# A change to a kernel

A Trainium2 kernel in raw Bass. Each change is traced through the code before it is run; then its result is given, and at the end why.

## The inputs

From the reference program:

~~~python
D_MODEL = 2048
BATCH = 1
SEQ = 256
DEPTH = 1
GRID_W = 64
MIX_WIDTH = D_MODEL
NA_WIDTH = D_MODEL // 4
NA_HEAD_DIM = 64
NA_HEADS = NA_WIDTH // NA_HEAD_DIM
NA_WIN_ROWS = 8
NA_WIN_COLS = 16
RW_WIDTH = 3 * D_MODEL // 8
RW_HEAD_DIM = 64
RW_HEADS = RW_WIDTH // RW_HEAD_DIM
DECAY_LORA = 64
ICLR_LORA = 64
GATE_LORA = 128
RET_WIDTH = MIX_WIDTH - NA_WIDTH - RW_WIDTH
RET_HEAD_DIM = 128
RET_HEADS = RET_WIDTH // RET_HEAD_DIM
RET_CHUNK = 128
NA_IN_COLS = 3 * NA_WIDTH
RW_IN_COLS = 3 * RW_WIDTH + 2 * DECAY_LORA + 2 * ICLR_LORA + GATE_LORA
RET_IN_COLS = 4 * RET_WIDTH
IN_COLS = NA_IN_COLS + RW_IN_COLS + RET_IN_COLS
D_FF = 4 * D_MODEL
NORM_EPS = 1e-6
LNX_EPS = 64e-5
kernel_name = 'hybrid_natten_rwkv7_retention_encoder'
_drawn_inputs = setup_inputs
def setup_inputs(seed: int = 0) -> dict:
    key = jax.random.key(seed)
    ks = jax.random.split(key, 24)
    f32 = jnp.float32
    def nrm(k, shape, scale):
        return jax.random.normal(k, shape, f32) * scale
    def gain(k, shape, base=1.0):
        return base + 0.05 * jax.random.normal(k, shape, f32)
    return {
        'x': nrm(ks[0], (BATCH, SEQ, D_MODEL), 1.0),
        'pre_mix_g': gain(ks[1], (DEPTH, D_MODEL)),
        'w_in': nrm(ks[2], (DEPTH, D_MODEL, IN_COLS), D_MODEL ** -0.5),
        'na_rpb': nrm(ks[3], (DEPTH, NA_HEADS, 2 * NA_WIN_ROWS - 1, 2 * NA_WIN_COLS - 1), 0.5),
        'rw_mu_prev': jax.random.uniform(ks[4], (DEPTH, RW_IN_COLS), f32, 0.0, 0.5),
        'rw_mu_next': jax.random.uniform(ks[5], (DEPTH, RW_IN_COLS), f32, 0.0, 0.5),
        'rw_w0': jax.random.uniform(ks[6], (DEPTH, 2, RW_WIDTH), f32, -4.0, 1.0),
        'rw_w2': nrm(ks[7], (DEPTH, 2, DECAY_LORA, RW_WIDTH), 0.5 * DECAY_LORA ** -0.5),
        'rw_a0': nrm(ks[8], (DEPTH, 2, RW_WIDTH), 0.5),
        'rw_a2': nrm(ks[9], (DEPTH, 2, ICLR_LORA, RW_WIDTH), 0.5 * ICLR_LORA ** -0.5),
        'rw_k_k': gain(ks[10], (DEPTH, RW_WIDTH), 0.85),
        'rw_k_a': gain(ks[11], (DEPTH, RW_WIDTH), 1.0),
        'rw_r_k': nrm(ks[12], (DEPTH, RW_HEADS, RW_HEAD_DIM), 0.1),
        'rw_g2': nrm(ks[13], (DEPTH, GATE_LORA, RW_WIDTH), GATE_LORA ** -0.5),
        'rw_lnx_g': gain(ks[14], (DEPTH, RW_WIDTH)),
        'rw_lnx_b': nrm(ks[15], (DEPTH, RW_WIDTH), 0.02),
        'w_out': nrm(ks[16], (DEPTH, MIX_WIDTH, D_MODEL), MIX_WIDTH ** -0.5),
        'post_mix_g': gain(ks[17], (DEPTH, D_MODEL)),
        'pre_mlp_g': gain(ks[18], (DEPTH, D_MODEL)),
        'w_up': nrm(ks[19], (DEPTH, D_MODEL, D_FF), D_MODEL ** -0.5),
        'w_down': nrm(ks[20], (DEPTH, D_FF, D_MODEL), D_FF ** -0.5),
        'post_mlp_g': gain(ks[21], (DEPTH, D_MODEL)),
    }
def setup_inputs(seed=0):
    import zlib
    import numpy as np
    out = dict(_drawn_inputs(seed))
    spreads = {}
    factors = {'rw_w2': 2.84, 'rw_k_k': 4.04, 'rw_lnx_b': 5.356}
    for name, (base, spread) in spreads.items():
        noise = np.random.default_rng([zlib.crc32(name.encode()), seed]).standard_normal(out[name].shape)
        drawn = base * np.exp(spread * noise) if base else spread * noise
        out[name] = __import__('jax').numpy.asarray(drawn.astype(out[name].dtype))
    for name, factor in factors.items():
        out[name] = (out[name] * factor).astype(out[name].dtype)
    return out
~~~

## The kernel

This version passes the check below. Parts that the changes do not touch are left out, as marked.

~~~python
from contextlib import ExitStack
import math
import numpy as np
import concourse.bass as bass
from concourse import mybir
ALU = mybir.AluOpType
ACT = mybir.ActivationFunctionType
F32 = mybir.dt.float32
F32R = mybir.dt.float32r
AX_X = mybir.AxisListType.X
P = 128
T = 256
# ... lines 13 to 18 left out
NA_T, RW_CT, RET_CT = 3 * NA_W // P, RW_W // P, RET_W // P
# ... lines 20 to 25 left out
C = 64
NC = T // C
LEVELS = [2, 4, 8, 16, 32]
# ... lines 29 to 80 left out
    table, at = {}, 0
# ... lines 82 to 87 left out
def constants():
# ... lines 89 to 94 left out
    half = np.arange(P) // C
# ... lines 96 to 114 left out
    off = np.stack([(j // (2 * m) == t // (2 * m)) & (j // m != t // m) for m in [1] + LEVELS], 1)
# ... lines 116 to 122 left out
    seen = (col[None] >= start[:, None]) & (col[None] < start[:, None] + WIN)
# ... lines 124 to 133 left out
def layer(nc, x, pre_mix_g, w_in, na_rpb, rw_mu_prev, rw_mu_next, rw_w0, rw_w2, rw_a0, rw_a2, rw_k_k, rw_k_a,
          rw_r_k, rw_g2, rw_lnx_g, rw_lnx_b, w_out, post_mix_g, pre_mlp_g, w_up, w_down, post_mlp_g,
          cst_d, late_d, decay_d, out):
    with ExitStack() as ctx:
# ... lines 138 to 153 left out
        bank = [psum[:, b] for b in range(8)]
# ... lines 155 to 159 left out
        def vect(name):
            return vec[:, VEC[name][0]:VEC[name][1]]
        ident, ones = const("ident"), const("ones")
        bm_mask = const("bm").rearrange("p (d e t) -> p d e t", d=2, e=2)
        off = const("off").rearrange("p (m t) -> p m t", t=C)
        eye = const("eye")
# ... lines 166 to 175 left out
        zr = cut(0, RW_CT, T)
        zk = cut(1536, RW_CT, T)
# ... lines 178 to 180 left out
        MAIN_T = (X1 - NR_MAIN) // T
        sig_w = cut(X1, 2, T)
        rate = cut(X1 + 512, 2, T)
        kkn = cut(X1 + 1024, T)
# ... lines 185 to 191 left out
        e_inc = cut(X2 + 512, T)
        e_exc = cut(X2 + 768, T)
        e_inv = cut(X2 + 1024, T)
        kd = cut(X2 + 1280, 2, T)
        bn = cut(X2 + 1792, T)
        kk_ss = bn
        tmp = cut(16640, T)
# ... lines 199 to 202 left out
        zd, zt, p1s = (late[:, w] for w in range(3))
# ... lines 204 to 211 left out
        ar, bms, az, bkt, uv, ec = [], [], [], [], [], []
        for q, at in enumerate((Q0, Q1)):
# ... lines 214 to 268 left out
        s = {n: sem(n) for n in (
            "x_in", "x_in_next", "ident_in", "consts_in", "vec_in", "lora_in", "g2_in", "bias_in", "table_in", "decay_in", "gain_in", "x_again", "out_written",
            "eps_set", "ss_done", "sq_done", "rs_done", "xn_ready", "xt_done", "h_hi", "h_lo",
# ... lines 272 to 279 stand in the diff
            "bias_ready", "vna_done", "vna_ready", "q_ready", "sc_done", "mx_ready", "p_ready", "rinv_ready",
            "pt_done", "pt_ready", "o_done", "yq_ready", "yqt_done", "y_na_hi", "y_na_lo",
            "silu_sig", "silu_ready", "rot_in", "rot_done", "qk_ready", "vt_done", "v_tok_ready", "st_done", "st_ready",
# ... lines 283 to 289 stand in the diff
            counter[0] += 1
            ins.then_inc(s[name], 1)
            eng.wait_ge(s[name], counter[0])
        def run(pieces):
            for piece in pieces:
                piece()
        def nothing():
            pass
        def stage_a(gap, feed, tilde, products, level, chunk, starts, closing=(), tail=()):
            def turn(t):
                p = t % 2
                steps = [step for n in range(NC) for step in chunk(t - 1, 1 - p, n)] if t else [nothing] * 3 * NC
                early, between, behind = [()] * 5, [()] * 5, [()] * 5
                if t < RW_CT - 1:
                    square, root, lora_first, lora_second, norm = feed(t + 1)
                    tl = tilde(t + 1, 1 - p)
                    early = [(root,), (), (norm, lora_first), (lora_second,), (tl[0],)]
# ... lines 307 to 349 left out
        def chunks(view):
            return view.rearrange("p (c t) -> p c t", t=C)
        @block.sync
        def _(sp):
            for t in range(TT):
                sp.dma_start(x_in[:, t], x[0, t * P:(t + 1) * P]).then_inc(s[("x_in", "x_in_next")[t]], 16)
            sp.dma_start(ident, cst_d[:, 0:P]).then_inc(s["ident_in"], 16)
# ... lines 357 to 368 left out
            def fetch(h):
                if h >= RAW:
                    sp.wait_ge(s["lo_half"], h - RAW + 1)
# ... lines 372 to 375 left out
                sp.dma_start(dst, src).then_inc(raw_in[h % RAW], 16)
            fetch(0)
            fetch(1)
            sp.dma_start(cst[:, P:CST_N], cst_d[:, P:CST_N]).then_inc(s["consts_in"], 16)
# ... lines 380 to 385 stand in the diff
                for r in range(ROWS):
                    src = bass.AP(tensor=na_rpb.tensor, offset=(r - i + 7) * 31 + WIN - 1 - (GRID_W - 1),
                                  ap=[[1, GRID_W], [15 * 31, NA_HEADS], [1, GRID_W]])
                    dst = bias[half:half + GRID_W, :, i // 2, r * GRID_W:(r + 1) * GRID_W]
                    sp.dma_start(dst, src).then_inc(s["bias_in"], 16)
            sp.dma_start(table, late_d).then_inc(s["table_in"], 16)
            sp.dma_start(decay.rearrange("p h x -> p (h x)"), decay_d).then_inc(s["decay_in"], 16)
            for h in range(BIAS_H, OUT_H + KT):
                fetch(h)
            sp.wait_ge(s["y_na_lo"], NA_T // 3)
            sp.wait_ge(s["y_lo"], RW_CT + RET_CT)
            sp.dma_start(x1, x[0].rearrange("(t p) d -> p t d", p=P)).then_inc(s["x_again"], 16)
            sp.dma_start(gains, post_mix_g.broadcast_to([P, D])).then_inc(s["gain_in"], 16)
            for h in range(OUT_H + KT, UP_H + KT):
                fetch(h)
            sp.wait_ge(s["x1_ready"], 2 * TT)
            sp.dma_start(gains, post_mlp_g.broadcast_to([P, D])).then_inc(s["gain_in"], 16)
            for h in range(UP_H + KT, END_H):
                fetch(h)
            for t in range(TT):
                for j in range(2):
                    cols = slice(j * HALF, (j + 1) * HALF)
                    sp.wait_ge(s["o_ready"], 2 * t + j + 1)
                    sp.dma_start(out[0, t * P:(t + 1) * P, cols], o_sb[:, t, cols]).then_inc(s["out_written"], 16)
            sp.wait_ge(s["out_written"], 16 * 2 * TT)
        @block.gpsimd
        def _(pool):
# ... lines 413 to 415 left out
            pool.dma_start(w2s, rw_w2.rearrange("l d r c -> (l d r) c")).then_inc(s["lora_in"], 16)
            pool.dma_start(a2s, rw_a2.rearrange("l d r c -> (l d r) c")).then_inc(s["lora_in"], 16)
# ... lines 418 to 445 stand in the diff
                run(steps)
                run(between)
                run(behind)
# ... lines 449 to 460 left out
            for h in range(NA_HEADS):
                b_h = bias[:, h].rearrange("p t (r c) -> p (t r) c", c=GRID_W)
                pool.tensor_tensor(b_h, b_h, win, ALU.add).then_inc(s["bias_ready"], 1)
# ... lines 464 to 474 left out
        def _(dve):
# ... lines 476 to 493 left out
            dve.tensor_tensor(small[:, 64:64 + RW_T], small[:, 64:64 + RW_T], vect("mun"), ALU.subtract).then_inc(
                s["coef_ready"], 1)
            dve.tensor_scalar(small[:, 32:32 + RW_CT], vect("ka"), -1.0, 1.0, ALU.mult, ALU.add)
            dve.tensor_scalar(small[:, 48:48 + RW_CT], vect("kk"), -1.0, None, ALU.mult).then_inc(s["coef_ready"], 1)
# ... lines 498 to 535 left out
            def crossed(dst, src, name):
                half = slice(NC, 2 * NC)
                for e in range(2):
                    h, o = slice(e * C, e * C + C), slice((1 - e) * C, (2 - e) * C)
                    last = dve.transpose(dst[o, half].rearrange("p n t -> p (n t)"),
                                         src[h, half].rearrange("p n t -> p (n t)"))
                last.then_inc(s[name], 1)
            def transposed(dst, src, d, name):
                half = slice(d * NC, (d + 1) * NC)
                dve.transpose(dst[:, half].rearrange("p n t -> p (n t)"), src[:, half].rearrange("p n t -> p (n t)")).then_inc(
                    s[name], 1)
            def feed(t):
# ... lines 548 to 553 stand in the diff
                                             ALU.mult).then_inc(s["kk_ready"], 1)
                return [nothing] * 4 + [kk_norm]
            def tilde(t, p):
                r_i = zr[:, t]
                def sums(d):
# ... lines 559 to 562 left out
                    dve.wait_ge(s["exp_ready"], 6 * t + 3 * d)
                    dve.tensor_tensor_scan(cs, keep, s_i, 0.0, ALU.mult, ALU.add).then_inc(s["cum_ready"], 1)
                    dve.wait_ge(s["cum_ready"], 5 * t + (2 * d + 1))
                    if d == 0:
                        dve.tensor_tensor(ce, cs, s_i, ALU.subtract).then_inc(s["cum_ready"], 1)
                    else:
                        dve.tensor_tensor(chunks(ce), chunks(cs)[:, :, C - 1:C].broadcast_to([P, NC, C]), chunks(cs),
# ... lines 570 to 595 stand in the diff
                        dve.tensor_tensor(bms[p][:, (2 * d + e) * NC:(2 * d + e + 1) * NC],
                                          bank[4 + e].rearrange("p (c t) -> p c t", t=P),
# ... lines 598 to 638 stand in the diff
                steps[3]()
                gap()
                run(early[3])
                steps[4]()
                gap()
                run(early[4])
            def level(t, p, n, steps, between, behind):
                def take_p(d):
                    half = slice(d * NC, (d + 1) * NC)
# ... lines 648 to 651 left out
                def take_q(d):
                    half = slice(d * NC, (d + 1) * NC)
                    q_ps = bank[4 + d][:, T:2 * T].rearrange("p (n t) -> p n t", t=C)
                    dve.wait_ge(s["q_done"], 10 * t + (2 * n + d + 1))
                    if n < len(LEVELS) - 1:
                        dve.tensor_tensor(zd[:, half], q_ps, zd[:, half], ALU.add).then_inc(s["zd_ready"], 1)
                        dve.wait_ge(s["zd_ready"], 10 * t + (2 * (n + 1) + d + 1))
# ... lines 659 to 662 left out
                    else:
                        dve.tensor_tensor(az[p][:, half], q_ps, zt[:, half], ALU.add).then_inc(s["z_ready"], 1)
# ... lines 665 to 674 left out
            def chunk(b, q, n):
                gy = [bank[e][:, 0:2 * C].rearrange("p (d v) -> p d v", d=2) for e in range(2)]
                both = slice(n, 2 * NC - n, 2 * NC - 1 - 2 * n)
                def g():
                    dve.wait_ge(s["gy_done"], 4 * b + (n + 1))
                    dve.tensor_copy(gs[C:P], gy[1][C:P]).then_inc(s["g_high"], 1)
                def u():
                    dve.wait_ge(s["u_done"], 4 * b + (n + 1))
                    dve.tensor_copy(uv[q][C:P, both, 1], bank[3][C:P, 0:2 * C].rearrange("p (d v) -> p d v", d=2)).then_inc(
# ... lines 684 to 699 left out
                def add_y():
                    if n < 2:
                        return
                    dve.wait_ge(s["y_done"], 4 * b + (n + 1))
# ... lines 704 to 707 left out
                    dve.tensor_tensor(y_i[C:P, order], gy[0][C:P], y_i[C:P, order], ALU.add).then_inc(s["y_added"], 1)
# ... lines 709 to 712 left out
            def norm_steps(tiles, count):
# ... lines 714 to 718 left out
                def sums():
# ... lines 720 to 724 left out
                def squares():
                    dve.wait_ge(s["bkt_done"], RW_CT)
# ... lines 727 to 729 left out
                def mean_square():
                    dve.tensor_scalar(rstd, rstd, 1.0 / C, LNX_EPS, ALU.mult, ALU.add).then_inc(s["ln_ms"], 1)
                def scale():
                    dve.wait_ge(s["ln_root"], count)
                    nxt(dve.reciprocal(rstd, rstd))
                    dve.tensor_tensor(y, y, rstd.unsqueeze(2).broadcast_to(wide), ALU.mult).then_inc(s["ln_ready"], 1)
# ... lines 736 to 807 left out
            dve.tensor_scalar(ss, ss, 1.0 / P, EPS, ALU.mult, ALU.add).then_inc(s["ret_ms"], 1)
# ... lines 809 to 812 left out
            dve.tensor_tensor(o_flat, o_flat, ss.unsqueeze(2).broadcast_to([P, RET_CT * TT, P]), ALU.mult).then_inc(
# ... lines 814 to 838 left out
            def add_half(dst, t, j, rs, name):
                cols = slice(j * HALF, (j + 1) * HALF)
                dve.scalar_tensor_tensor(dst[:, t, cols], y_sb[:, t, cols], rs, x1[:, t, cols], ALU.mult,
                                         ALU.add).then_inc(s[name], 1)
# ... lines 843 to 881 left out
        def _(act):
# ... lines 883 to 897 left out
            def split_h(gain, blocks=range(KT)):
                for k in blocks:
                    act.wait_ge(s["xt_done"], gain[1] + k + 1)
                    act.activation(act_hi[:, k], bank[2 + k % 6][:, 0:T], ACT.Copy,
                                   scale=vect(gain[0])[:, k:k + 1]).then_inc(s["h_hi"], 1)
            def hi(h):
# ... lines 904 to 906 left out
                act.activation(w_hi[:, h % SPLIT], raw[:, h % RAW], ACT.Copy).then_inc(s["hi_half"], 1)
# ... lines 908 to 911 left out
            def to_zs(g):
# ... lines 913 to 916 left out
                act.activation(zpad[:, g % 2, 0:len(tiles), 1:T + 1], ps.rearrange("p (a t) -> p a t", t=T), ACT.Copy)
                for j, n in enumerate(tiles):
                    ct = RW_ORDER[n]
                    last = act.activation(z_of(ct), ps[:, j * T:(j + 1) * T], ACT.Copy, scale=small[:, 64 + ct:65 + ct])
                last.then_inc(s["bank_free"], 1)
            def to_nr(g):
                tiles = group_tiles(g)
                j = tiles[0] - RW_T
                act.wait_ge(s["gemm_half"], 2 * (tiles[-1] + 1))
# ... lines 926 to 937 stand in the diff
            def drain_until(depth):
                while at["drain"] < GROUPS and KT * (group_tiles(at["drain"])[-1] + 1) <= depth:
# ... lines 940 to 953 left out
            def feed(t):
                def square():
                    act.wait_ge(s["pad_free"], 3 + GROUP_OF[K_(t)])
                    act.wait_ge(s["kk_summed"], t)
                    act.activation(kk_sq, zk[:, t], ACT.Square, scale=vect("kk")[:, t:t + 1]).then_inc(s["kk_sqd"], 1)
                def root():
                    act.wait_ge(s["kk_summed"], t + 1)
                    act.wait_ge(s["tilde_ready"], 2 * t)
# ... lines 962 to 965 left out
                def lora(d):
                    act.wait_ge(s["cum_ready"], 5 * t)
                    act.wait_ge(s["kb_ready"], 2 * t)
                    act.wait_ge(s["lora_done"], 2 * t + d + 1)
                    for n, (dst, bias_name) in enumerate(((sig_w, "w0"), (rate, "a0"))):
                        act.activation(dst[:, d], bank[2][:, n * T:(n + 1) * T], ACT.Sigmoid,
                                       bias=vect(bias_name)[:, d * RW_CT + t:d * RW_CT + t + 1]).then_inc(
# ... lines 973 to 980 left out
                return [square, root, lora_first, lora_second, nothing]
            def tilde(t, p):
                def decays(d):
                    if d == 0:
                        act.wait_ge(s["kd_summed"], t)
                        act.wait_ge(s["tilde_ready"], 2 * t)
                        act.wait_ge(s["lora_free"], 4 * t + 4)
                        for e in range(2):
# ... lines 989 to 994 stand in the diff
                    act.activation(e_exc, ce, ACT.Exp, scale=-DECAY).then_inc(s["exp_ready"], 1)
# ... lines 996 to 1001 stand in the diff
                return [lambda: decays(0), nothing, lambda: again(0), lambda: decays(1), nothing, lambda: again(1)]
            def products(t, p, steps, early):
                steps[0]()
                gap()
                run(early[0])
# ... lines 1007 to 1012 stand in the diff
                        s["bkt_ready"], 1)
                steps[2]()
                gap()
                run(early[2])
                steps[3]()
                gap()
                run(early[3])
                steps[4]()
# ... lines 1021 to 1029 left out
            def chunk(b, q, n):
                gy = [bank[e][:, 0:2 * C].rearrange("p (d v) -> p d v", d=2) for e in range(2)]
                both = slice(n, 2 * NC - n, 2 * NC - 1 - 2 * n)
                def g():
                    act.wait_ge(s["gy_done"], 4 * b + (n + 1))
                    act.activation(gs[0:C], gy[0][0:C], ACT.Copy).then_inc(s["g_low"], 1)
                def u():
                    act.wait_ge(s["u_done"], 4 * b + (n + 1))
                    act.activation(uv[q][0:C, both, 0], bank[3][0:C, 0:2 * C].rearrange("p (d v) -> p d v", d=2),
                                   ACT.Copy).then_inc(s["u_low"], 1)
                def y():
                    if n >= 2:
                        return
                    act.wait_ge(s["y_done"], 4 * b + (n + 1))
# ... lines 1044 to 1046 left out
                    act.activation(y_i[C:P, order], gy[0][C:P], ACT.Copy).then_inc(s["y_copied"], 1)
                return g, u, y
            rstd = small[:, 128:128 + RW_CT * NC]
            def root(tiles, count):
                act.wait_ge(s["ln_ms"], count)
                part = rstd[:, tiles.start * NC:tiles.stop * NC]
                act.activation(part, part, ACT.Sqrt).then_inc(s["ln_root"], 1)
            def take_gate(n):
                act.wait_ge(s["gate_done"], n + 1)
                act.activation(gate[:, 2 * n:2 * n + 2].rearrange("p a t -> p (a t)"), gate_bank[n], ACT.Copy).then_inc(
# ... lines 1057 to 1064 left out
            for t in range(TT):
                act.wait_ge(s["vna_done"], t + 1)
                act.wait_ge(s["y_added"], 2 * RW_CT)
                act.activation(v_na[:, t], bank[6 + t], ACT.Copy).then_inc(s["vna_ready"], 1)
            act.wait_ge(s["y_rw_ready"], 1)
            act.activation(silu_s, ret_g, ACT.Sigmoid).then_inc(s["silu_sig"], 1)
            for t in range(RW_CT):
                act.activation(act_hi[:, NA_T // 3 + t], y_rw[:, t], ACT.Copy).then_inc(s["y_rw_hi"], 1)
            act.wait_ge(s["silu_ready"], 1)
            def turn(i):
# ... lines 1075 to 1084 left out
                act.activation(v_tok, bank[7][:, 0:T].rearrange("p (t v) -> p t v", t=TT), ACT.Copy).then_inc(
# ... lines 1086 to 1089 left out
                if attend:
                    act.wait_ge(s["rinv_ready"], i + 1)
                    act.wait_ge(s["o_done"], i + 1)
                    for e in range(2):
                        for t in range(TT):
                            n = 2 * e + t
                            act.activation(yq[:, t, e * C:(e + 1) * C], bank[6][:, (2 * t + e) * C:(2 * t + e + 1) * C],
                                           ACT.Copy, scale=small[:, 168 + n:169 + n]).then_inc(s["yq_ready"], 1)
                act.wait_ge(s["ro_done"], i + 1)
                act.wait_ge(s["ro_ready"], 3 * i)
                act.activation(o_all[:, i].rearrange("p t v -> p (t v)"), bank[7][:, T:2 * T],
                               ACT.Copy).then_inc(s["ro_ready"], 1)
# ... lines 1102 to 1104 left out
                if attend:
                    act.wait_ge(s["yqt_done"], i + 1)
                    act.activation(act_hi[:, i], bank[6][:, T:2 * T], ACT.Copy).then_inc(s["y_na_hi"], 1)
# ... lines 1108 to 1112 left out
            for h in range(RET_CT):
                act.wait_ge(s["yf_ready"], h + 1)
                act.activation(act_hi[:, (NA_W + RW_W) // P + h], y_f[:, h], ACT.Copy).then_inc(s["y_ret_hi"], 1)
# ... lines 1116 to 1155 left out
            def u_split(m):
                act.wait_ge(s["relu_free"], 3 + m // 2)
                act.wait_ge(s["gemm_half"], DOWN_H - 1 if m < U_RING else DOWN_H + 2 * (m - U_RING) + 2)
                act.activation(u_hi[:, m % U_RING], u[:, m], ACT.Copy).then_inc(s["uhi_done"], 1)
# ... lines 1160 to 1169 left out
        def _(pe):
            def turned(src, first):
                def turn_block(k, t):
                    if k in (0, KT // 2):
                        pe.wait_ge(s["xn_ready"], 2 * TT * (first // KT) + 2 * t + 1 + k // (KT // 2))
# ... lines 1175 to 1179 left out
                for k in range(6, KT):
                    pe.wait_ge(s["h_lo"], first + k - 5)
# ... lines 1182 to 1199 left out
            def gap():
                g = at_gap[0]
                for x in range(DONE[g], DONE[g + 1]):
                    n, kt = x // KT, x % KT
                    q = group_of_tile(n)
                    first = group_tiles(q)[0] == n
# ... lines 1206 to 1211 left out
            def feed(t):
# ... lines 1213 to 1223 left out
                    pe.matmul(bank[2][:, 0:T], ones, kk_sq, start=True, stop=True).then_inc(s["kk_summed"], 1)
                def lora_first():
                    if t == 0:
# ... lines 1227 to 1233 stand in the diff
                    lora(1)
                return [nothing, kk_sum, lora_first, lora_second, nothing]
            def tilde(t, p):
                return [nothing] * 6
# ... lines 1238 to 1243 stand in the diff
                            h = slice(e * C, e * C + C)
                            last = pe.matmul(bank[4 + e][:, c * P:(c + 1) * P], bk[h, d, c, e * C:e * C + P],
                                             ar[p][h, d, c, e * C:e * C + P], start=True, stop=True)
                    last.then_inc(s["bm_done"], 1)
# ... lines 1248 to 1254 stand in the diff
                    for c in range(NC):
                        for e in range(2):
                            h, o = slice(e * C, e * C + C), slice((1 - e) * C, (2 - e) * C)
                            last = pe.matmul(bank[2][o, c * C:(c + 1) * C], vst[h, c * C:(c + 1) * C], ident[h, h],
                                             start=True, stop=True)
                    last.then_inc(s["vb_done"], 1)
# ... lines 1261 to 1265 left out
                pe.wait_ge(s["bm_ready"], 4 * t + 2)
# ... lines 1267 to 1271 left out
                pe.wait_ge(s["bm_ready"], 4 * t + 4)
# ... lines 1273 to 1278 left out
                last.then_inc(s["bkt_done"], 1)
# ... lines 1280 to 1288 left out
                pe.wait_ge(s["bkt_ready"], 2 * t + 2)
            def level(t, p, n, steps, between, behind):
                crossing = n < len(LEVELS) - 1
                def tiles():
                    for m in range(NC):
                        for d in range(2):
                            for e in range(2):
                                h, o = slice(e * C, e * C + C), slice((1 - e) * C, (2 - e) * C)
                                yield m, d, e, h, o if d and crossing else h
                def make_p():
                    pe.wait_ge(s["zd_ready"], 10 * t + (2 * n + 2))
                    for m, d, e, h, to in tiles():
                        last = pe.matmul(bank[4 + d][to, m * C:(m + 1) * C], bms[p][h, (2 * d + e) * NC + m, h],
                                         zd[h, d * NC + m], start=True, stop=True)
# ... lines 1303 to 1309 stand in the diff
                        last = pe.matmul(bank[4 + d][h, T + m * C:T + (m + 1) * C], by[at, d * NC + m],
                                         of[at, d * NC + m], start=True, stop=True)
# ... lines 1312 to 1314 left out
                run(steps[:1])
                gap()
                run(between)
                make_q()
                run(steps[1:])
                gap()
                run(behind)
            def chunk(b, q, n):
# ... lines 1323 to 1328 stand in the diff
                    else:
# ... lines 1330 to 1343 stand in the diff
                            for e in range(2):
                                h = slice(e * C, e * C + C)
                                last = pe.matmul(gy[e][h, at[d]], ar[q][h, d, cd[d], 2 * e * C:2 * e * C + C], state[h, d],
                                                 start=False, stop=True, skip_group_check=True)
# ... lines 1348 to 1363 left out
                def state_and_y():
                    pe.wait_ge(s["u_low"], 4 * b + (n + 1))
                    pe.wait_ge(s["u_high"], 4 * b + (n + 1))
                    if n < NC - 1:
                        for d in range(2):
                            for e in range(2):
                                last = pe.matmul(bank[3][e * C:(e + 1) * C, d * C:(d + 1) * C],
                                                 bkt[q][:, e, d * NC + cd[d]], uv[q][:, d * NC + cd[d], e],
                                                 start=True, stop=True)
                        last.then_inc(s["s_done"], 1)
                    for d in range(2):
                        for e in range(2):
                            o = slice((1 - e) * C, (2 - e) * C)
                            last = pe.matmul(gy[e][o, at[d]], bms[q][:, (2 * d + e) * NC + cd[d], o],
# ... lines 1378 to 1383 stand in the diff
                for t in range(2 * n, 2 * n + 2):
                    last = pe.matmul(gate_bank[n][:, (t % 2) * T:(t % 2 + 1) * T], g2s[:, t * P:(t + 1) * P], z_gd,
# ... lines 1386 to 1483 left out
            def rows(n, lhs_hi, lhs_lo, first=False, final=False):
                def part(t, j):
                    h = 2 * n + j
                    tokens = slice(t * P, (t + 1) * P)
                    for lhs, w, start, stop in ((lhs_hi, w_hi, first, False), (lhs_hi, w_lo, False, False),
                                                (lhs_lo, w_hi, False, final)):
                        for b in range(2):
                            last = pe.matmul(bank[4 * t + 2 * j + b], lhs[:, tokens],
                                             w[:, h % SPLIT, b * 512:(b + 1) * 512], start=start, stop=stop)
                    return last
                pe.wait_ge(s["lo_half"], 2 * n + 1)
                if final:
                    pe.wait_ge(s["lo_half"], 2 * n + 2)
                    part(0, 0).then_inc(s["quarter_done"], 1)
                    part(0, 1).then_inc(s["quarter_done"], 1)
                    part(1, 0).then_inc(s["quarter_done"], 1)
                    part(1, 1).then_inc(s["gemm_half"], 2)
                    return
                for j in range(2):
# ... lines 1503 to 1507 left out
                    part(0, j).then_inc(s["gemm_half"], 1)
# ... lines 1509 to 1539 left out
~~~

## The check

Each version is built for the chip and then run in the instruction-level simulator with its race detector on. The run must end, and the outputs must be finite and agree with the reference within bounds. A version can fail by a data race, a semaphore race, a deadlock, NaN or inf, wrong values, a read of memory that it has not written, or a refusal by the build. The simulator fills memory that was never written with NaN and refuses most reads of bytes that still belong to an earlier tile.

## Change 1, to the kernel above

~~~diff
--- before.py
+++ after.py
@@ -272,8 +272,8 @@
             "vec_t", "vec_ready", "coef_ready",
             "hi_half", "lo_half", "gemm_half", "bank_free", "pad_free", "zs_ready",
             "lora_done", "lora_free", "wd_ready", "quarter_done", "kk_sqd", "kk_summed", "kk_root", "kk_ready",
-            "cum_ready", "exp_ready", "kb_ready", "bonus_in", "kd_scaled", "kd_summed", "v_copied", "tilde_ready", "again_ready", "bm_done",
-            "bkt_done", "vb_done", "bm_ready", "bkt_ready", "vb_ready", "zd_ready", "zt_ready", "p0_ready",
+            "cum_ready", "exp_ready", "kb_ready", "bonus_in", "kd_scaled", "kd_ready", "kd_summed", "v_copied", "tilde_ready", "again_ready", "bm_done",
+            "bkt_done", "vb_done", "bm_ready", "bkt_ready", "v_taken", "bonus_out", "query_ready", "zd_ready", "zt_ready", "zt_first", "p0_low", "p0_high",
             "p1_done", "v_part", "p1_ready", "q_done", "z_ready", "gy_done", "g_low", "g_high", "u_done", "u_low", "u_high",
             "s_done", "s_ready", "dec_ready", "y_done", "y_copied", "y_added",
             "ln_ms", "ln_root", "ln_ready", "gate_done", "gate_ready", "yt_done", "y_rw_ready",
@@ -283,7 +283,7 @@
             "ro_done", "ro_ready", "ret_ms", "ret_root", "ret_rs", "on_ready", "ont_done", "yf_ready", "y_ret_hi",
             "y_rw_hi", "y_lo", "yss_done", "ypart_done", "yroot_done", "yrs_done", "x1_ready", "hss_done", "hpart_done", "hroot_done", "hrs_done",
             "relu_free", "uhi_done", "ulo_done", "o_ready",
-            "dve_step", "pool_step")}
+            "dve_step")}
         raw_in = [sem(f"raw_in{r}") for r in range(RAW)]
         block = ctx.enter_context(nc.Block())
         def link(eng, counter, name, ins):
@@ -380,6 +380,7 @@
             for h in range(2, BIAS_H):
                 fetch(h)
             sp.wait_ge(s["tilde_ready"], 2 * RW_CT)
+            sp.wait_ge(s["query_ready"], 2 * RW_CT)
             sp.wait_ge(s["y_done"], NC * (RW_CT - 1))
             for i in range(ROWS):
                 half = GRID_W * (i % 2)
@@ -418,28 +419,59 @@
             def feed(t):
                 return [nothing] * 5
             def tilde(t, p):
-                def direction(d):
-                    pool.wait_ge(s["kd_scaled"], 2 * t + (d + 1))
-                    pool.tensor_tensor(kd[:, d], kd[:, d], zk[:, t], ALU.mult).then_inc(s["pool_step"], 1)
+                def key_rate(d):
                     pool.wait_ge(s["kk_ready"], t + 1)
                     pool.wait_ge(s["tilde_ready"], 2 * t + d)
                     pool.tensor_tensor(bn, kkn, rate[:, d], ALU.mult).then_inc(s["kb_ready"], 1)
                 def first():
                     pool.wait_ge(s["pad_free"], 3 + max(GROUP_OF[K_(t)], GROUP_OF[V_(t)]))
-                    direction(0)
-                def second_and_bonus():
-                    direction(1)
-                    pool.wait_ge(s["pool_step"], 2 * t + 2)
+                    for d in range(2):
+                        pool.wait_ge(s["kd_scaled"], 2 * t + (d + 1))
+                        pool.tensor_tensor(kd[:, d], kd[:, d], zk[:, t], ALU.mult).then_inc(s["kd_ready"], 1)
+                    key_rate(0)
+                def bonus():
+                    pool.wait_ge(s["kd_ready"], 2 * t + 2)
                     pool.wait_ge(s["vb_done"], t)
                     pool.tensor_tensor(tmp, kd[:, 0], kd[:, 1], ALU.add).then_inc(s["kd_summed"], 1)
                     pool.tensor_copy(vst, zv[:, t]).then_inc(s["v_copied"], 1)
-                return [first, nothing, second_and_bonus] + [nothing] * 3
+                def queries(d):
+                    pool.wait_ge(s["kk_ready"], t + 1)
+                    pool.wait_ge(s["exp_ready"], 6 * t + (3 * d + 2))
+                    if t >= 2:
+                        pool.wait_ge(s["y_done"], 4 * (t - 1))
+                    a_ = ar[p][:, d]
+                    pool.tensor_tensor(a_[:, :, 0:C], chunks(kkn), chunks(e_exc), ALU.mult)
+                    pool.tensor_tensor(a_[:, :, C:2 * C], chunks(zr[:, t]), chunks(e_inc), ALU.mult).then_inc(
+                        s["query_ready"], 1)
+                def bonus_and_queries():
+                    bonus()
+                    queries(0)
+                return [first, bonus_and_queries, lambda: key_rate(1), nothing, lambda: queries(1), nothing]
             def products(t, p, steps, early):
                 if t == RW_CT - 1:
                     pool.wait_ge(s["kb_ready"], 2 * RW_CT)
                     pool.wait_ge(s["tilde_ready"], 2 * RW_CT)
                     pool.dma_start(g2s, rw_g2[0]).then_inc(s["g2_in"], 16)
-                for n in range(5):
+                def first_inverse(d):
+                    pool.wait_ge(s["bm_ready"], 4 * t + (2 * d + 2))
+                    half = slice(d * NC, (d + 1) * NC)
+                    if d == 0:
+                        pool.wait_ge(s["query_ready"], 2 * t + 2)
+                        for e in range(2):
+                            h = slice(e * C, e * C + C)
+                            last = pool.tensor_tensor(p1s[h, half], bms[p][h, e * NC:(e + 1) * NC, h],
+                                                      off[h, 0].unsqueeze(1).broadcast_to([C, NC, C]), ALU.mult)
+                        last.then_inc(s["p0_low"], 1)
+                        pool.wait_ge(s["p0_low"], t + 1)
+                    else:
+                        pool.wait_ge(s["p0_high"], t + 1)
+                    pool.tensor_tensor(zt[:, half], p1s[:, half], eye.unsqueeze(1).broadcast_to([P, NC, C]),
+                                       ALU.add).then_inc(s["zt_first"], 1)
+                first_inverse(0)
+                steps[0]()
+                run(early[0])
+                first_inverse(1)
+                for n in range(1, 5):
                     steps[n]()
                     run(early[n])
             def level(t, p, n, steps, between, behind):
@@ -548,6 +580,7 @@
                 def kk_norm():
                     dve.wait_ge(s["kk_root"], t + 1)
                     dve.wait_ge(s["kb_ready"], 2 * t)
+                    dve.wait_ge(s["query_ready"], 2 * t)
                     nxt(dve.tensor_scalar(kk_ss, kk_ss, 1e-12, None, ALU.max))
                     nxt(dve.reciprocal(kk_ss, kk_ss))
                     dve.scalar_tensor_tensor(kkn, zk[:, t], small[:, 48 + t:49 + t], kk_ss, ALU.mult,
@@ -570,26 +603,23 @@
                                           ALU.subtract).then_inc(s["cum_ready"], 1)
                         dve.wait_ge(s["cum_ready"], 5 * t + 4)
                         dve.tensor_tensor(cs, ce, s_i, ALU.add).then_inc(s["cum_ready"], 1)
-                def queries(d):
-                    dve.wait_ge(s["kk_ready"], t + 1)
+                def keys(d):
                     dve.wait_ge(s["exp_ready"], 6 * t + (3 * d + 3))
                     last_t = C - 1 if d == 0 else 0
                     dve.tensor_copy(ec[p][:, d], chunks(e_inc)[:, :, last_t])
-                    a_ = ar[p][:, d]
-                    dve.tensor_tensor(a_[:, :, 0:C], chunks(kkn), chunks(e_exc), ALU.mult)
-                    dve.tensor_tensor(a_[:, :, C:2 * C], chunks(r_i), chunks(e_inc), ALU.mult)
-                def keys(d):
+                    dve.wait_ge(s["kd_ready"], 2 * t + (d + 1))
                     dve.wait_ge(s["kb_ready"], 2 * t + (d + 1))
                     k_ = bk[:, d]
                     dve.scalar_tensor_tensor(k_[:, :, 0:C], chunks(bn), -1.0, chunks(e_inv), ALU.mult, ALU.mult)
                     dve.tensor_tensor(k_[:, :, C:2 * C], chunks(kd[:, d]), chunks(e_inv), ALU.mult).then_inc(
                         s["tilde_ready"], 1)
-                return [lambda d=d, part=part: part(d) for d in range(2) for part in (sums, queries, keys)]
+                return [lambda d=d, part=part: part(d) for d in range(2) for part in (sums, lambda d: None, keys)]
             def products(t, p, steps, early):
                 r_i, v_i = zr[:, t], zv[:, t]
-                dve.wait_ge(s["kd_summed"], t + 1)
-                dve.scalar_tensor_tensor(tmp, tmp, vect("rk")[:, t:t + 1], r_i, ALU.mult, ALU.mult).then_inc(
-                    s["bonus_in"], 1)
+                def bonus():
+                    dve.wait_ge(s["kd_summed"], t + 1)
+                    dve.scalar_tensor_tensor(tmp, tmp, vect("rk")[:, t:t + 1], r_i, ALU.mult, ALU.mult).then_inc(
+                        s["bonus_in"], 1)
                 def mask_products(d):
                     dve.wait_ge(s["bm_done"], 2 * t + (d + 1))
                     for e in range(2):
@@ -598,41 +628,37 @@
                                           bm_mask[:, d, e].unsqueeze(1).broadcast_to([P, NC, P]),
                                           ALU.mult).then_inc(s["bm_ready"], 1)
                 def first_inverse(d):
-                    dve.wait_ge(s["bm_ready"], 4 * t + (2 * d + 2))
-                    for e in range(2):
-                        h = slice(e * C, e * C + C)
-                        to = slice((1 - e) * C, (2 - e) * C) if d else h
-                        last = dve.tensor_tensor(p1s[to, d * NC:(d + 1) * NC],
-                                                 bms[p][h, (2 * d + e) * NC:(2 * d + e + 1) * NC, h],
-                                                 off[h, 0].unsqueeze(1).broadcast_to([C, NC, C]), ALU.mult)
-                    last.then_inc(s["p0_ready"], 1)
-                    dve.wait_ge(s["p0_ready"], 2 * t + (d + 1))
-                    dve.tensor_tensor(zt[:, d * NC:(d + 1) * NC], p1s[:, d * NC:(d + 1) * NC],
-                                      eye.unsqueeze(1).broadcast_to([P, NC, C]), ALU.add).then_inc(s["zt_ready"], 1)
-                    dve.wait_ge(s["zt_ready"], 10 * t + (d + 1))
+                    half = slice(d * NC, (d + 1) * NC)
+                    if d:
+                        dve.wait_ge(s["bm_ready"], 4 * t + 4)
+                        for e in range(2):
+                            h, o = slice(e * C, e * C + C), slice((1 - e) * C, (2 - e) * C)
+                            last = dve.tensor_tensor(p1s[o, half], bms[p][h, (2 + e) * NC:(3 + e) * NC, h],
+                                                     off[h, 0].unsqueeze(1).broadcast_to([C, NC, C]), ALU.mult)
+                        last.then_inc(s["p0_high"], 1)
+                def first_transposed(d):
+                    dve.wait_ge(s["zt_first"], 2 * t + (d + 1))
                     if d:
                         crossed(zd, zt, "zd_ready")
                     else:
                         transposed(zd, zt, d, "zd_ready")
-                def take_v():
+                def take_bonus():
                     dve.wait_ge(s["vb_done"], t + 1)
-                    uv_d = uv[p].rearrange("p (d c) e v -> p d c e v", d=2)
-                    v_ps = bank[2][:, 0:T].rearrange("p (c v) -> p c v", v=C)
-                    for d in range(2):
-                        dve.tensor_copy(uv_d[C:P, d, :, 0, :], v_ps[C:P])
-                        dve.tensor_copy(uv_d[0:C, d, :, 1, :], v_ps[0:C]).then_inc(s["vb_ready"], 1)
-                    dve.tensor_tensor(r_i, bank[2][:, T:2 * T], v_i, ALU.mult).then_inc(s["vb_ready"], 1)
+                    dve.wait_ge(s["v_taken"], t + 1)
+                    dve.tensor_tensor(r_i, bank[2][:, T:2 * T], v_i, ALU.mult).then_inc(s["bonus_out"], 1)
                 mask_products(0)
                 steps[0]()
-                first_inverse(0)
                 gap()
                 run(early[0])
+                bonus()
                 mask_products(1)
+                first_inverse(1)
                 steps[1]()
-                first_inverse(1)
+                first_transposed(0)
                 gap()
                 run(early[1])
-                take_v()
+                take_bonus()
+                first_transposed(1)
                 steps[2]()
                 gap()
                 run(early[2])
@@ -926,12 +952,13 @@
                 if j + 1 >= ZPAD_TILE:
                     act.wait_ge(s["pad_free"], 2 + RW_GROUPS)
                 if MAIN_T <= j < MAIN_T + 4:
-                    act.wait_ge(s["vb_ready"], 3 * (j - MAIN_T + 2))
+                    act.wait_ge(s["bonus_out"], j - MAIN_T + 2)
                     act.wait_ge(s["v_copied"], j - MAIN_T + 2)
                 if j >= MAIN_T + 4:
                     act.wait_ge(s["lora_done"], 2 * RW_CT)
                 if j >= MAIN_T + 6:
                     act.wait_ge(s["tilde_ready"], 2 * RW_CT)
+                    act.wait_ge(s["query_ready"], 2 * RW_CT)
                     act.wait_ge(s["kd_summed"], RW_CT)
                 act.activation(cut(nr_at(j), 2 * T), bank[6 + g % 2], ACT.Copy).then_inc(s["bank_free"], 1)
             at = {"gap": 0, "hi": 1, "drain": 0}
@@ -989,6 +1016,7 @@
                             act.activation(kd[:, e], rate[:, e], ACT.Identity, bias=small[:, 32 + t:33 + t],
                                            scale=vect("ka")[:, t:t + 1]).then_inc(s["kd_scaled"], 1)
                     act.wait_ge(s["cum_ready"], 5 * t + (3 * d + 2))
+                    act.wait_ge(s["query_ready"], 2 * t + d)
                     if d == 1:
                         act.wait_ge(s["tilde_ready"], 2 * t + 1)
                     act.activation(e_inc, cs, ACT.Exp, scale=-DECAY).then_inc(s["exp_ready"], 1)
@@ -996,6 +1024,7 @@
                     act.activation(e_inv, cs, ACT.Exp, scale=DECAY).then_inc(s["exp_ready"], 1)
                 def again(d):
                     act.wait_ge(s["tilde_ready"], 2 * t + (d + 1))
+                    act.wait_ge(s["query_ready"], 2 * t + (d + 1))
                     for v in (ar[p][:, d], bk[:, d]):
                         last = act.activation(v[C:P, :, 2 * C:3 * C], v[C:P, :, 0:C], ACT.Copy)
                     last.then_inc(s["again_ready"], 1)
@@ -1007,6 +1036,13 @@
                 steps[1]()
                 gap()
                 run(early[1])
+                act.wait_ge(s["vb_done"], t + 1)
+                uv_d = uv[p].rearrange("p (d c) e v -> p d c e v", d=2)
+                v_ps = bank[2][:, 0:T].rearrange("p (c v) -> p c v", v=C)
+                for d in range(2):
+                    act.activation(uv_d[C:P, d, :, 0, :], v_ps[C:P], ACT.Copy)
+                    last = act.activation(uv_d[0:C, d, :, 1, :], v_ps[0:C], ACT.Copy)
+                last.then_inc(s["v_taken"], 1)
                 act.wait_ge(s["bkt_done"], t + 1)
                 for e in range(2):
                     act.activation(bkt[p][:, e], bank[4 + e].rearrange("p (n k) -> p n k", k=C), ACT.Copy).then_inc(
@@ -1227,7 +1263,7 @@
                         pe.wait_ge(s["wd_ready"], 1)
                         pe.wait_ge(s["lora_in"], 32)
                     pe.wait_ge(s["kk_root"], t + 1)
-                    pe.wait_ge(s["vb_ready"], 3 * t)
+                    pe.wait_ge(s["bonus_out"], t)
                     lora(0)
                 def lora_second():
                     pe.wait_ge(s["lora_free"], 4 * t + 2)
@@ -1238,6 +1274,7 @@
             def products(t, p, steps, early):
                 def key_products(d):
                     pe.wait_ge(s["tilde_ready"], 2 * t + (d + 1))
+                    pe.wait_ge(s["query_ready"], 2 * t + (d + 1))
                     pe.wait_ge(s["again_ready"], 2 * t + (d + 1))
                     for c in range(NC):
                         for e in range(2):
@@ -1248,7 +1285,6 @@
                 def bonus_and_v():
                     pe.wait_ge(s["v_copied"], t + 1)
                     pe.wait_ge(s["bonus_in"], t + 1)
-                    pe.wait_ge(s["vb_ready"], 3 * t)
                     if t < RW_CT - 1:
                         pe.wait_ge(s["kk_root"], t + 2)
                     pe.matmul(bank[2][:, T:2 * T], ones, tmp, start=True, stop=True)
@@ -1303,7 +1339,10 @@
                         if m == NC - 1 and e == 1:
                             last.then_inc(s["p1_done"], 1)
                 def make_q():
-                    pe.wait_ge(s["zt_ready"], 10 * t + (2 * n + 2))
+                    if n == 0:
+                        pe.wait_ge(s["zt_first"], 2 * t + 2)
+                    else:
+                        pe.wait_ge(s["zt_ready"], 8 * t + 2 * n)
                     pe.wait_ge(s["p1_ready"], 10 * t + (2 * n + 2))
                     by, of = (zt, p1s) if crossing else (p1s, zt)
                     for m, d, e, h, at in tiles():
@@ -1323,6 +1362,16 @@
                 gy = [bank[e][:, 0:2 * C].rearrange("p (d v) -> p d v", d=2) for e in range(2)]
                 cd = (n, NC - 1 - n)
                 at = (0, 1) if n < 2 else (1, 0)
+                def v_part(m):
+                    slot = (0, 1) if m < 2 else (1, 0)
+                    for d in range(2):
+                        c = (m, NC - 1 - m)[d]
+                        for e in range(2):
+                            h, o = slice(e * C, e * C + C), slice((1 - e) * C, (2 - e) * C)
+                            last = pe.matmul(gy[e][h, slot[d]], bms[q][o, (2 * d + e) * NC + c, h],
+                                             uv[q][o, d * NC + c, e], start=d == 0, stop=m == 0,
+                                             skip_group_check=True)
+                    return last
                 def g():
                     if n in (0, 3):
                         pe.wait_ge(s["y_added"], 2 * b + n // 3)
@@ -1330,14 +1379,10 @@
                         pe.wait_ge(s["y_copied"], 2 * b + n)
                     if n == 0:
                         pe.wait_ge(s["z_ready"], 2 * b + 2)
-                    for d in range(2):
-                        for e in range(2):
-                            h, o = slice(e * C, e * C + C), slice((1 - e) * C, (2 - e) * C)
-                            last = pe.matmul(gy[e][h, at[d]], bms[q][o, (2 * d + e) * NC + cd[d], h],
-                                             uv[q][o, d * NC + cd[d], e], start=d == 0, stop=n == 0,
-                                             skip_group_check=True)
+                    if n == 0:
+                        pe.wait_ge(s["v_taken"], b + 1)
+                        last = v_part(0)
                     if n:
-                        last.then_inc(s["v_part"], 1)
                         pe.wait_ge(s["s_ready"], 3 * b + n)
                         pe.wait_ge(s["v_part"], 3 * b + n)
                         for d in range(2):
@@ -1378,6 +1423,8 @@
                                              uv[q][:, d * NC + cd[d], e], start=n == 0 and d == 0, stop=True,
                                              skip_group_check=True)
                     last.then_inc(s["y_done"], 1)
+                    if n < NC - 1:
+                        v_part(n + 1).then_inc(s["v_part"], 1)
                 return g, u, state_and_y
             def gate_products(n):
                 pe.wait_ge(s["g2_in"], 16)
~~~

### Trace

1. Hunks in order.
 - Semaphores: adds `kd_ready`, `v_taken`, `bonus_out`, `query_ready`, `zt_first`, `p0_low`, `p0_high`; drops `vb_ready`, `p0_ready`, `pool_step`.
 - sync: one more wait before the bias loads.
 - gpsimd `tilde`: both `kd` products come first, the bonus sum moves to slot 1, and `queries` (`ar[p]` columns 0:2C) arrives from Vector.
 - gpsimd `products`: makes `p1s` half 0 and both `zt` halves.
 - Vector: `kk_norm` gains a wait; `keys` takes the `ec` copy; `bonus` moves later; the `uv` copies go.
 - Scalar: drain waits; `decays`/`again` waits; the V copies from bank 2 into `uv[p]`.
 - PE: bank 2 waits renamed; `make_q` waits recounted; `v_part(n+1)` moves to the end of `state_and_y(n)`, banks 0 and 1.

2. `queries(d)` inputs. Scalar raises `exp_ready` for `e_inc`, `e_exc`, `e_inv` in that order, so `6 * t + (3 * d + 2)` covers the first two: t=0 gives 2 and 5, t=3 gives 20 and 23. `kkn` is covered by `kk_ready >= t + 1`. For `zr[:, t]`, gpsimd waited on `pad_free` for the K and V groups, without naming R. `exp_ready` also follows `cum_ready` from Vector's `sums`. The order of the groups is in left-out lines, so no printed line shows R late.

3. Can inputs be overwritten under gpsimd? `e_inc`/`e_exc` are rewritten after `act.wait_ge(s["query_ready"], 2 * t + d)`: for d=1 of t=0 this is 1, the end of `queries(0)`; for t=1, d=0 it is 2. `ec` also reads `e_inc`, and `tilde_ready` still covers that read because the `ec` copy precedes the keys on the in-order Vector queue. `kkn` is rewritten after `query_ready >= 2 * t`. `zr[:, t]` is rewritten in `take_bonus`, after `mask_products(1)` waited on `bm_done` 2t+2, for which PE waited on `query_ready` 2t+2. All closed.

4. The `ar[p]` output. Its last reader is chunk t-2, whose fourth `y_done` is 4(t-2)+4 = 4(t-1), exactly the wait for t >= 2. The first of the two products carries no increment; the second's completion covers it, since each Q7 core takes instructions in FIFO order and all eight must finish. Readers `again` and `key_products` wait on `query_ready` 2t+d+1.

5. Could that `y_done` wait deadlock? Vector `keys(0)` needs `kd_ready` and `kb_ready`, both issued in gpsimd's `first` before `queries(0)`. Scalar `again(0)` does wait on `queries(0)`, so Scalar's `u` of chunk 3 must precede it. The placement of slots 1 to 5 is in left-out lines 307 to 349. The old Vector code wrote `ar` in the same slot with no printed wait for its readers, which points to a slot late in the turn. No cycle is visible.

6. `kd`, `tmp`, `bn`. Scalar scales both `kd` halves in `decays(0)`, so both `kd_scaled` counts 2t+1 and 2t+2 arrive for `first`. `keys(d)` waits on `kd_ready` 2t+d+1. `tmp` and `vst` are rewritten after `vb_done >= t`, the last PE matmul reading them. `bn` for d=1 waits on `tilde_ready` 2t+1. These close.

7. First inverse, half 0. Vector's `bm_ready` 4t+2 is raised after its last `take_q` of turn t-1, which waited on `q_done` for all ten; so PE reads of `p1s`/`zt` and Vector's `zt` read are over. The index `e*NC` equals the old `(2*d+e)*NC` at d=0. Inputs and output share start partition 0 or 64, all in SBUF. `p0_low` t+1 separates writer and reader.

8. Half 1. Vector crosses halves into `p1s[o, half]`, raises `p0_high` once per t, and gpsimd adds `eye` after t+1. `first_transposed(d)` waits on `zt_first` 2t+d+1. `zd_ready` still rises by 2 plus 8 per turn, so 10t thresholds hold. `zt_ready` loses its initial two: level n waits for 8t+2n, which is 2 at level 1 and 8 at level 4 of turn 0; level 0 uses `zt_first` 2t+2. Consistent.

9. Order loop in `products`: Vector now runs `steps[0]` before `bonus`. Would PE need `bonus_in` before its own `steps[0]`? `bonus_and_v` also waits on `kk_root` t+2, raised by Scalar's `early[0]`, which follows Scalar's `steps[0]` waiting on PE's `gy_done`. PE must therefore already run `steps[0]` first. gpsimd issues `first_inverse(0)` before its own `steps[0]`, so Vector's `first_transposed(0)` is fed.

10. V copies on Scalar. Readable data: `vb_done >= t + 1`. `uv[p]` was last read by chunk t-2; `vb_done` comes from a later matmul, and matmuls complete in program order. Vector reads bank 2 only after `v_taken`, so the two engines do not collide there. For t < RW_CT - 1 the next PE use, `lora_first(t+1)`, waits on `bonus_out` t+1, which follows `v_taken`. The removed `vb_ready` 3t in `bonus_and_v` is covered because PE already waited on `bonus_out` t in `lora_first(t)`. Scalar blocking on `vb_done` before `steps[2]` is safe: for t < RW_CT - 1 `lora_first` at PE's `early[2]` already depended on it, and PE's `state_and_y` needs only the earlier `u_low`/`u_high`.

11. Early `v_part(n+1)`. It skips the `y_copied`/`y_added` wait. Does it hit the Y being read? It writes `gy[e][h]`: bank 0 partitions 0–63 and bank 1 partitions 64–127. Y lives in `gy[e][o]`: bank 0 partitions 64–127 and bank 1 partitions 0–63. Same banks, different quadrants; the Trainium skill's PSUM page measures such pairs as clean and states that `first_mm` clears only the quadrants written. The G values it overwrites were copied before `g_low`/`g_high`, hence before `u_low`/`u_high`.

12. Counts: `v_part` rises after chunks 0, 1, 2, giving 3b+1 to 3b+3; g(1) to g(3) wait on exactly those. g(0) calls `v_part(0)` after `v_taken >= b + 1`, covering later parts too. d=0 starts and d=1 overwrites cleared bits, as before; Y's state matmul remains behind the old waits in g.

13. Remaining waits: the drain swaps `vb_ready` 3(k) for `bonus_out` k, and the bias load and last drain tiles add `query_ready` 2*RW_CT, a count reached at t = RW_CT-1.

14. No fault follows from printed lines. The riskiest new access is `v_part(n+1)` beside Y reads in banks 0 and 1, closed by the quadrant split of `h` and `o`; next is gpsimd's `ar` write, closed by `y_done >= 4 * (t - 1)`. The remaining doubt is a wait cycle through the unseen slot order. The forecast is a pass.

Verdict before the run: it passes the check (chance of passing: 75 in 100).

### Result

The version passed the check. It also gave the right result on a Trainium2 chip.

## Why change 1 passed

A near version failed with a data race:

~~~text
RaceCondition: Serialization hazard (Pool instruction with Q7 core 4 reading SBUF partitions 64-79 then Pool instruction with Q7 core 0 reading SBUF partitions 64-79): the earlier instruction is Pool instruction #31 and engine Pool is only synchronized with Pool instructions through #29 when the current instruction issues; two Q7 cores both reading, or both writing, the same 16 SBUF partitions at the same time can corrupt data and hang the Pool engine (seen on trn2 hardware). Make the Pool engine wait for the earlier instruction's completion before it issues the current one.
Earlier instruction:
[cut]
~~~

From that version to this one:

~~~diff
--- before.py
+++ after.py
@@ -457,4 +457,5 @@
                     half = slice(d * NC, (d + 1) * NC)
                     if d == 0:
+                        pool.wait_ge(s["query_ready"], 2 * t + 2)
                         for e in range(2):
                             h = slice(e * C, e * C + C)
~~~

The easiest place to break is the start of Pool's `first_inverse(0)`. Its two multiplies run on half the partitions. For `e` = 1 the operands start at 64, so core 0 handles partitions 64-79. In the full-height multiplies of `queries(1)` just before, core 4 handles those partitions.

The earlier wait does not order the two. `bm_ready` at 4t+2 comes from `mask_products(0)`, whose `bm_done` needs `query_ready` only at 2t+1, that is `queries(0)`. What holds is `pool.wait_ge(s["query_ready"], 2 * t + 2)`: the second multiply of `queries(1)` raises that count on completion.

The near version lacks exactly this line. Its message names core 4, then core 0, both reading partitions 64-79, with Pool synchronized through #29 only. #31 is likely a multiply of `queries(1)`; the message text is cut before naming it.

The change back to full height is covered too: `pool.wait_ge(s["p0_low"], t + 1)` precedes the `zt` addition.

The rule on two cores reading the same 16 partitions comes from the message. The Trainium skill's GPSIMD page says that consecutive Pool instructions are no barrier between cores, and warns of reading what another core wrote.

The trace in hindsight. The forecast was right, but no step tested the hazard that the near version hit. Step 7 came closest: it saw start partitions 0 or 64, yet asked only about legality, other engines and the `p0_low` wait, and passed over the `query_ready` wait.

One step is false in part. Step 9: "`bonus_and_v` also waits on `kk_root` t+2"; that wait stands under `if t < RW_CT - 1`, so it is absent at t = 5. The pass settles that no cycle arises there.

Steps 2 and 5 left group order and slot order open as lying in left-out lines; the pass closes both. Step 11's link from G copies to `u_low`/`u_high` also rests on left-out lines. The counts in steps 3, 4, 8 and 12 recompute correctly.

To carry over. When work moved to Pool mixes full-height operands with operands starting at partition 64, map cores from each start partition. Check that Pool waits for the earlier instruction's own completion at each switch, even when both only read; a wait on another engine's count may cover only an earlier Pool instruction.
